# A change to a kernel

A Trainium2 kernel in raw Bass. Each change is traced through the code before it is run; then its result is given, and at the end why.

## The inputs

From the reference program:

~~~python
D_MODEL = 1024
BATCH = 1
SEQ = 512
DEPTH = 2
ATTN_HEADS = 8
ATTN_HEAD_DIM = 64
ATTN_WIDTH = ATTN_HEADS * ATTN_HEAD_DIM
IDX_HEADS = 4
IDX_HEAD_DIM = 64
MAX_TOPK = 256
Q_BLOCK = 128
HGRN_HEADS = 4
HGRN_KEY_DIM = 128
HGRN_VAL_DIM = 128
HGRN_F_WIDTH = HGRN_HEADS * HGRN_KEY_DIM
HGRN_WIDTH = HGRN_HEADS * HGRN_VAL_DIM
HGRN_CHUNK = 64
D_FF = -(-8 * D_MODEL // (3 * 256)) * 256
ROPE_THETA = 10000.0
EPS = 1e-6
IN_WIDTHS = (ATTN_WIDTH, ATTN_WIDTH, ATTN_WIDTH,
             IDX_HEADS * IDX_HEAD_DIM, IDX_HEAD_DIM, IDX_HEADS,
             HGRN_F_WIDTH, HGRN_F_WIDTH, HGRN_WIDTH, HGRN_WIDTH,
             D_MODEL, D_MODEL)
D_IN = sum(IN_WIDTHS)
DEPTH_2 = 1
N_META = 16
GRID_W = 64
HEAD_DIM = 64
A_HEADS = 8
A_KV_HEADS = 2
A_GROUP = A_HEADS // A_KV_HEADS
A_WIDTH = A_HEADS * HEAD_DIM
A_KV_WIDTH = A_KV_HEADS * HEAD_DIM
B_HEADS = 4
B_VDIM = 2 * HEAD_DIM
B_WIDTH = B_HEADS * B_VDIM
MIX_WIDTH = A_WIDTH + B_WIDTH
_drawn_inputs = setup_inputs
def setup_inputs(seed=0):
    out = dict(first_inputs(seed))
    for name, value in second_inputs(seed + 1).items():
        if name != "x":
            out[name + "_2"] = value
    return out
def setup_inputs(seed=0):
    import zlib
    import numpy as np
    out = dict(_drawn_inputs(seed))
    spreads = {}
    factors = {'norm_mix': 4.128,
     'norm_ffn': 3.59,
     'q_norm': 8.0,
     'k_norm': 8.0,
     'hgrn_norm': 8.0,
     'hgrn_lower_bound': 4.838,
     'a_q_norm_g_2': 8.0,
     'a_k_norm_g_2': 8.0,
     'b_lambda_q2_2': 21.706,
     'b_lambda_k2_2': 64.0,
     'meta_tokens_2': 3.763,
     'b_q_norm_g_2': 8.0,
     'b_k_norm_g_2': 8.0,
     'b_lambda_q1_2': 5.399,
     'b_lambda_k1_2': 8.0,
     'b_subln_g_2': 8.0,
     'ffn_norm_g_2': 8.0}
    for name, (base, spread) in spreads.items():
        noise = np.random.default_rng([zlib.crc32(name.encode()), seed]).standard_normal(out[name].shape)
        drawn = base * np.exp(spread * noise) if base else spread * noise
        out[name] = __import__('jax').numpy.asarray(drawn.astype(out[name].dtype))
    for name, factor in factors.items():
        out[name] = (out[name] * factor).astype(out[name].dtype)
    return out
~~~

## The kernel

This version passes the check below. Parts that the changes do not touch are left out, as marked.

~~~python
from contextlib import ExitStack
import numpy as np
import concourse.bass as bass
from concourse import mybir
F32 = mybir.dt.float32
F32R = mybir.dt.float32r
I32 = mybir.dt.int32
ACT = mybir.ActivationFunctionType
ALU = mybir.AluOpType
AX = mybir.AxisListType
P = 128
D = 1024
T = 512
KT = D // P
# ... lines 15 to 22 left out
AH, AD = 8, 64
IH = 4
HH = 4
# ... lines 26 to 32 stand in the diff
BOFF = [0, 128, 384, 768]
BIG = 2.0 ** 63
C_ONES, C_IDENT, C_BLOCK, C_CAUSAL = (P * i for i in range(4))
# ... lines 36 to 42 left out
META = 16
TM = T + META
L2 = LAYERS
GRID = 64
# ... lines 47 to 53 left out
HALVES = (slice(0, HALF), slice(HALF, T))
# ... lines 55 to 67 left out
def weight_plan():
    chunks, tiles, ready, midway = [], [], {}, [0]
    def tile(name, bank, chunk_end=True):
# ... lines 71 to 73 left out
    def first_mixer(l):
        for i, n in enumerate(("ik", "iq0", "iq1", "q0", "q1", "q2", "q3", "k0", "k1", "k2", "k3")):
# ... lines 76 to 129 left out
    bank = dict(tiles)
    seq, before, last, used = {}, {}, {}, [0] * NB
    for n, b in tiles:
        before[n], last[b] = last.get(b), n
        seq[n] = used[b]
        used[b] += not counted_apart(n[1])
# ... lines 136 to 142 stand in the diff
PAIRS_A = 4
STEPS = TB * UNITS
# ... lines 145 to 157 left out
def program(nc, wst, xin, pos, cst, vec, cst2, meta, gates, out):
    chunks, index, ready, bankof, seq, before = weight_plan()
    ctx = ExitStack()
    with ctx:
# ... lines 162 to 176 left out
        WK = 107.25
# ... lines 178 to 182 left out
        iqk = sbt("iqk", WK + 48, 3, T)
# ... lines 184 to 236 left out
        ang, kk, rr, rc = (sbt(f"ang{i}", WK + 2 + 2 * i, T) for i in range(4))
        ps = ctx.enter_context(nc.psum_tensor("ps", [P, 8 * 512], F32))
# ... lines 239 to 245 stand in the diff
            return ps[:, at:at + TM]
        ones, ident, block, causal = (kc[:, P * i:P * i + P] for i in range(4))
        inv = kc[:, C_INV:C_INV + 1]
        eps = small[:, 127:128]
        def sem(name):
            return ctx.enter_context(nc.semaphore(name))
# ... lines 252 to 258 left out
        in_dma = sem("in_dma")
        pos_dma = sem("pos_dma")
        x_dma = [[sem(f"x_dma{half}{i}") for i in range(4)] for half in range(2)]
        cst_dma = sem("cst_dma")
# ... lines 263 to 268 stand in the diff
        sum_done = sem("sum_done")
        ms_done = sem("ms_done")
# ... lines 271 to 275 left out
        sin_ready = sem("sin_ready")
# ... lines 277 to 281 left out
        is_ready = sem("is_ready")
        relu_ready = sem("relu_ready")
        relu_used = sem("relu_used")
# ... lines 285 to 368 left out
        def taken(eng, name):
            l, n = name
            if n.startswith(("wo", "dn")):
                kind, i = n[:2], int(n[2])
                if i in tail(l, kind) and n[-1] != "b":
                    eng.wait_ge(x_half, l + 1)
                else:
                    eng.wait_ge(x_new, 8 * (2 * l + (kind == "dn")) + i + 1)
            elif n.startswith("ph"):
                eng.wait_ge(stage_used, 8 * l + int(n[2:]) + 1)
            elif n[0] == "g" and n[1].isdigit():
                eng.wait_ge(gs_ready, FT * l + int(n[1:]) + 1)
            elif n.startswith("u"):
                eng.wait_ge(act_ready, FT * l + int(n[1:]) + 1)
            else:
                eng.wait_ge(acc_free[bankof[name]], seq[name] + 1)
# ... lines 385 to 394 left out
        def _(eng):
# ... lines 396 to 408 left out
            eng.dma_start(kc[:, P:C_W], cst[:, P:C_W]).then_inc(cst_dma, 16)
# ... lines 410 to 424 left out
        def _(eng):
            rounds = len(chunks) // WSLOTS
            def split(c, s, landed):
                eng.wait_ge(w_dma[s], landed)
                eng.sem_inc(w_seen, 1)
                for i, part in enumerate((slice(0, 512), slice(512, 1024))):
# ... lines 431 to 433 left out
                    eng.tensor_tensor(w_lo[s][:, part], w_raw[s][:, part], w_hi[s][:, part].bitcast(F32), ALU.subtract)\
# ... lines 435 to 460 left out
            for n in range(2, 2 * L2 + 1, 2):
                ahead = index[(n // 2, "ik" if n < 2 * L2 else "qa0")] + 4
# ... lines 463 to 471 left out
        def _(eng):
            step, after = chain(eng, astep)
            eng.dma_start(kc[:, 0:P], cst[:, 0:P]).then_inc(in_dma, 16)
            eng.dma_start(vecs[:, :], vec).then_inc(in_dma, 16)
            eng.preload_act_table_set(LN_EXP)
# ... lines 477 to 490 stand in the diff
            def free(ins, name):
                ins.then_inc(acc_free[bankof[name]], 1)
            def square(n, j, half=None):
# ... lines 494 to 500 left out
                cols = slice(0, T) if half is None else HALVES[half]
# ... lines 502 to 505 left out
            def norm(n):
                squares(n)
                eng.preload_act_table_set(LN_EXP)
# ... lines 509 to 517 left out
            def first_norm():
                behind = {5: (0, 1), 6: (2, 3), 7: (4, 5, 6, 7)}
                first_squares(0, range(KT))
                for half, cols in enumerate(HALVES):
                    r = bank(6 + half, 0, HALF)
                    eng.wait_ge(ms_done, half + 1)
                    after(step(eng.activation(r, r, ACT.Ln, scale=1.0 / D, bias=eps)))
                    eng.activation(r, r, ACT.Exp, scale=-0.5).then_inc(rstd_ready, 1)
# ... lines 526 to 530 left out
            def normalise(n):
                square(n, 7, 0)
                for half, cols in enumerate(HALVES):
                    eng.wait_ge(ms_done, rstd_before(n) + half + 1)
                    after(step(eng.activation(rstd[:, cols], bank(6 + half, 0, HALF), ACT.Ln, scale=1.0 / D, bias=eps)))
                    eng.activation(rstd[:, cols], rstd[:, cols], ACT.Exp, scale=-0.5).then_inc(rstd_ready, 1)
# ... lines 537 to 548 left out
            def norm_behind(n):
# ... lines 550 to 561 left out
                eng.preload_act_table_set(LN_EXP)
                eng.wait_ge(ms_done, rstd_before(n) + 1)
                after(step(eng.activation(rstd[:, :], bank(6), ACT.Ln, scale=1.0 / D, bias=eps)))
                after(step(eng.activation(rstd[:, :], rstd[:, :], ACT.Exp, scale=-0.5)))
# ... lines 566 to 580 left out
            def head_norm_2(r):
# ... lines 582 to 585 left out
                after(step(eng.activation(rrs2[r % 2][:, 0:w], bank(6 + r % 2, 0, w), ACT.Ln, scale=1.0 / AD, bias=eps)))
                eng.activation(rrs2[r % 2][:, 0:w], rrs2[r % 2][:, 0:w], ACT.Exp, scale=-0.5).then_inc(rrs_ready, 1)
            for l in range(LAYERS):
                if l:
                    norm(2 * l)
# ... lines 591 to 596 stand in the diff
                        iw_rows = slice(AD, AD + IH)
                        eng.activation(iwt[iw_rows, :], a[iw_rows, :], ACT.Copy, scale=1.0 / 16).then_inc(iw_ready, 1)
                    free(eng.activation(raw[r % TURNS][:, :], a, ACT.Copy), (l, n))
                    taken(eng, (l, n))
# ... lines 601 to 607 stand in the diff
                def qk_copy(i):
                    r = i + 3
                    n = (l, f"q{i}" if i < 4 else f"k{i - 4}")
                    a = acc(n)
                    if r >= TURNS:
                        eng.wait_ge(rope_done, 11 * l + r - TURNS + 1)
                    free(eng.activation(raw[r % TURNS][:, :], a, ACT.Copy), n)
                    taken(eng, n)
                    exchange(11 * l + r, raw[r % TURNS])
                def qk_square(i):
                    r = i + 3
                    taken(eng, (l, f"q{i}" if i < 4 else f"k{i - 4}"))
# ... lines 620 to 622 left out
                def qk_norm(i):
                    eng.wait_ge(rms_ready, 8 * l + i + 1)
# ... lines 625 to 636 stand in the diff
                    qk_square(i)
                    if i:
# ... lines 639 to 647 left out
                def exps(p, lo, hi):
                    eng.wait_ge(negm_ready, 4 * l + p + 1)
                    for n in range(lo, hi):
                        b, i = n // 2, n % 2
                        x = p_sb[i][:, b, 0:NKEYS[b]]
                        eng.activation(x, x, ACT.Exp, scale=AD ** -0.5, bias=small[:, 8 + n:9 + n],
                                       accum_out=small[:, 32 + n:33 + n]).then_inc(p_exp, 1)
                def turned(p):
                    for b in range(TB):
# ... lines 657 to 659 left out
                        eng.activation(pt_sb[0][:, 0:b + 1, b * P:(b + 1) * P],
                                       bank(TURN_BANKS[b % 2][0], 0, NKEYS[b]).rearrange("p (k q) -> p k q", q=P),
# ... lines 662 to 680 left out
                eng.activation(xf[0], fl, ACT.Exp, scale=-1.0).then_inc(prep_a, 1)
                taken(eng, (l, "hg2"))
                taken(eng, (l, "hg3"))
                eng.wait_ge(prep_v, 2 * l + 1)
                if l:
                    for h in range(HH):
                        k = step(eng.activation(b_sb[:, h, :], xl[0][:, h, :], ACT.Ln,
                                                scale=lbv[3][:, h:h + 1], bias=small[:, 126:127]))
                eng.activation(xf[1], xf[0], ACT.Ln, bias=small[:, 126:127]).then_inc(prep_a, 1)
# ... lines 690 to 693 left out
                eng.activation(fl, fl, ACT.Exp, scale=-1.0).then_inc(prep_a, 1)
# ... lines 695 to 698 left out
                eng.preload_act_table_set(LN_EXP)
                def gate(i):
# ... lines 701 to 705 left out
                    taken(eng, (l, f"gate{i}"))
                    eng.dma_start(gates[g], gt[i % 2][:, :]).then_inc(gate_out[i % 2], 16)
                bl = b_sb[:, :, :].rearrange("p a b -> p (a b)")
                def decay(j):
                    eng.wait_ge(lvd, 9 * l + j)
                    if j <= LEVELS:
# ... lines 712 to 714 left out
                        step(eng.activation(xa, xa, ACT.Exp))
                        eng.activation(xb, bb, ACT.Exp).then_inc(lve, 1)
                    elif j == 8:
                        eng.wait_ge(lv_mm, 8 * l + 7)
                        eng.activation(xf[0], bl, ACT.Exp).then_inc(lve, 1)
                        totals = b_sb[:, :, :].rearrange("p h (n t) -> p (h n) t", t=P)[:, :, P - 1]
                        eng.activation(small[:, 96:112], totals, ACT.Exp).then_inc(et_ready, 1)
                    else:
                        eng.activation(xf[1], xf[1], ACT.Exp).then_inc(lve, 1)
# ... lines 724 to 736 left out
                for h in range(HH):
# ... lines 738 to 756 left out
                    k = step(eng.activation(ors[:, :], bank(6 + h % 2), ACT.Ln, scale=1.0 / P, bias=eps))
                    after(k)
                    eng.activation(ors[:, :], ors[:, :], ACT.Exp, scale=-0.5).then_inc(ors_ready, 1)
                split_y(6)
                split_y(7)
                def fetch(i):
# ... lines 763 to 765 left out
                    elif i == 0:
# ... lines 767 to 784 left out
                        fetch(i + 2)
                if l == LAYERS - 1:
# ... lines 787 to 792 stand in the diff
            eng.wait_ge(mm_ms, 1)
            after(step(eng.activation(small[:, 96:112], bank(7, 0, META), ACT.Ln, scale=1.0 / D, bias=eps)))
            eng.activation(small[:, 96:112], small[:, 96:112], ACT.Exp, scale=-0.5).then_inc(mm_rs, 1)
            eng.wait_ge(lam_sum, 1)
            eng.activation(small[:, 50:52], bank(7, 64, 2), ACT.Exp).then_inc(lam_exp, 1)
            squares(2 * L2)
            eng.preload_act_table_set(LN_EXP)
            normalise(2 * L2)
            eng.dma_start(kc2[:, :], cst2).then_inc(in2_dma, 16)
            for r in range(len(R2_NAMES)):
# ... lines 803 to 814 left out
                taken(eng, n)
# ... lines 816 to 826 left out
            taken(eng, (L2, "vam"))
# ... lines 828 to 834 left out
            def exps(t):
# ... lines 836 to 838 left out
                for i in range(2):
                    s, col = 2 * t + i, 8 * (u % 2) + 2 * b + i
                    eng.wait_ge(nm2_ready, s + 1)
                    eng.activation(pe[u % 2][:, 2 * b + i, :], score_tile(u, i), ACT.Exp,
# ... lines 843 to 854 left out
            def turned_meta(u):
                rows = 2 * META if u < PAIRS_A else META
                eng.wait_ge(tm_ready, u + 1)
                eng.activation(ptm[0:rows, :], bank(6)[0:rows, :], ACT.Copy).then_inc(tm_taken, 1)
# ... lines 859 to 876 left out
            def result_norm(h):
                eng.wait_ge(oms2_ready, h + 1)
                after(step(eng.activation(ors2[:, :], bank(6), ACT.Ln, scale=1.0 / P, bias=eps)))
                eng.activation(ors2[:, :], ors2[:, :], ACT.Exp, scale=-0.5).then_inc(ors2_ready, 1)
# ... lines 881 to 905 left out
        def _(eng):
# ... lines 907 to 910 left out
            eng.wait_ge(in_dma, 32)
            lbv = [small[:, 64 + 4 * i:68 + 4 * i] for i in range(8)]
# ... lines 913 to 915 left out
            def norm(n, between={}):
                g = V_NORM + 8 * n
                for half, cols in enumerate(HALVES):
                    eng.wait_ge(rstd_ready, rstd_before(n) + half + 1)
                    done = tiles_before(n) + 8 * half
                    for j in range(KT + 1):
# ... lines 922 to 926 left out
                        if j:
                            i = j - 1
                            eng.wait_ge(hi_ready, done + i + 1)
                            eng.tensor_tensor(h_lo[:, i, cols], htb[i % 2][:, cols], h_hi[:, i, cols].bitcast(F32),
                                              ALU.subtract).then_inc(h_ready, 1)
# ... lines 932 to 940 left out
                       .then_inc(first_sum, 1)
            def first_norm():
# ... lines 943 to 948 stand in the diff
                            if j >= 2:
                                eng.wait_ge(h_ready, 8 * half + j - 1)
                            eng.scalar_tensor_tensor(bank(4 + j % 2, 0, HALF), x_sb[:, j, cols], vecs[:, j:j + 1],
                                                     bank(6 + half, 0, HALF), ALU.mult, ALU.mult).then_inc(ht_ready, 1)
                        if j:
                            i = j - 1
                            eng.wait_ge(hi_ready, 8 * half + i + 1)
                            eng.tensor_tensor(h_lo[:, i, cols], bank(4 + i % 2, 0, HALF), h_hi[:, i, cols].bitcast(F32),
                                              ALU.subtract).then_inc(h_ready, 1)
                        if half == 0 and j in behind:
                            first_sums(1, behind[j])
            def scaled_rest(n, j):
                g = V_NORM + 8 * n + j
                eng.wait_ge(hi_ready, tiles_before(n) + j + 1)
                eng.scalar_tensor_tensor(h_lo[:, j, :], x_sb[:, j, :], vecs[:, g:g + 1], h_hi[:, j, :].bitcast(F32),
                                         ALU.mult, ALU.subtract).then_inc(h_ready, 1)
            def angles():
                eng.wait_ge(pos_dma, 16)
                after(step(eng.tensor_copy(ang[:, :], posi[:, :])))
                after(step(eng.tensor_scalar(ang[:, :], ang[:, :], inv, None, ALU.mult)))
                magic = 1.5 * 2.0 ** 23
                after(step(eng.tensor_scalar(kk[:, :], ang[:, :], float(1 / (2 * np.pi)), magic, ALU.mult, ALU.add)))
                after(step(eng.tensor_scalar(kk[:, :], kk[:, :], magic, None, ALU.subtract)))
            def reduced_angles():
                c1 = 6.28125
                c2 = float(np.floor((2 * np.pi - c1) * 2 ** 17) / 2 ** 17)
                c3 = float(2 * np.pi - c1 - c2)
# ... lines 976 to 988 stand in the diff
                after(step(eng.tensor_tensor(lbv[2], lbv[2], lbv[4], ALU.mult)))
                after(step(eng.tensor_tensor(lbv[3], lbv[1], lbv[2], ALU.add)))
# ... lines 991 to 1006 stand in the diff
                if j >= 2:
                    eng.wait_ge(sum_done, done + j - 1)
# ... lines 1009 to 1036 left out
            def ffn(l):
                chunk0 = index[(l, "g0")]
                eng.wait_ge(rstd_ready, rstd_before(2 * l + 1) + 1)
                def tile(r, s):
# ... lines 1041 to 1051 left out
                    eng.tensor_tensor(a_lo[:, i, :].rearrange("p o t -> p (o t)"), ft[s][:, :],
                                      a_hi[:, i, :].rearrange("p o t -> p (o t)").bitcast(F32), ALU.subtract)\
# ... lines 1054 to 1057 left out
            def meta_norm():
# ... lines 1059 to 1067 left out
                eng.tensor_tensor(hm_lo[:, :, :], sqm[:, :, :], hm_hi[:, :, :].bitcast(F32), ALU.subtract)\
                   .then_inc(hm_ready, 1)
                eng.wait_ge(lam_exp, 1)
                after(step(eng.tensor_tensor(small[:, 52:53], small[:, 50:51], small[:, 51:52], ALU.subtract)))
                after(step(eng.tensor_scalar(small[:, 52:53], small[:, 52:53], -1.0, -LAM_INIT, ALU.mult, ALU.add)))
                after(step(eng.tensor_scalar(small[:, 53:54], vecs[:, V_SUB:V_SUB + 1], 1.0 - LAM_INIT, None, ALU.mult)))
            def rope_2(r):
                n = R2_NAMES[r]
                taken(eng, (L2, n))
# ... lines 1077 to 1101 left out
                elif n[0] == "k":
# ... lines 1103 to 1138 left out
            def result_lower(u):
                eng.wait_ge(ysp_hi, 8 * L2 + u + 1)
                y = kept[u][:, :] if u < KEPT else bank(7) if u < PAIRS_A else osb2[:, :]
                eng.tensor_tensor(h_lo[:, u, :], y, h_hi[:, u, :].bitcast(F32), ALU.subtract).then_inc(ysp_lo, 1)
# ... lines 1143 to 1146 left out
            for l in range(LAYERS):
                if l:
                    step(eng.tensor_copy(bias_t[:, 0:P], causal))
# ... lines 1150 to 1158 stand in the diff
                    i = r - 3
                    dst = iqk[:, r, :] if r < 3 else q_sb[:, i, :] if i < 4 else k_sb[:, i - 4, :]
                    name = (l, ("ik", "iq0", "iq1")[r] if r < 3 else f"q{i}" if i < 4 else f"k{i - 4}")
                    taken(eng, name)
# ... lines 1163 to 1180 left out
                    if r < 3:
                        rows = slice(0, AD if r == 0 else P)
                        eng.tensor_tensor(dst[rows, :], rope_cos[rows, :], rt2[rows, :], ALU.add).then_inc(rope_done, 1)
# ... lines 1184 to 1193 left out
                for u in range(12):
                    b, h = 1 + u // 4, u % 4
                    nk = NKEYS[b]
                    w = small[:, 16 + 4 * b + h:17 + 4 * b + h]
                    eng.wait_ge(relu_ready, 12 * l + u + 1)
                    if h == 0:
                        ins = eng.tensor_scalar(score[:, b - 1, 0:nk], relu_tile(u, nk), w, None, ALU.mult)
                    else:
                        eng.wait_ge(relu_used, 12 * l + u)
                        ins = eng.scalar_tensor_tensor(score[:, b - 1, 0:nk], relu_tile(u, nk), w,
                                                       score[:, b - 1, 0:nk], ALU.mult, ALU.add)
                    ins.then_inc(relu_used, 1)
                eng.wait_ge(relu_used, 12 * (l + 1))
# ... lines 1207 to 1210 left out
                for i in range(8):
                    for _ in range(2):
                        for b in (1, 2, 3):
                            after(last[b])
                            last[b] = step(eng.max(m8[b], score[:, b - 1, 0:NKEYS[b]]))
                        for b in (1, 2, 3):
                            after(last[b])
                            s = score[:, b - 1, 0:NKEYS[b]]
                            last[b] = step(eng.match_replace(s, m8[b], s, MARK))
                    rope(3 + i)
                for b in (1, 2, 3):
                    after(last[b])
                    k = step(eng.tensor_scalar(bias_t[:, BOFF[b]:BOFF[b] + NKEYS[b]], score[:, b - 1, 0:NKEYS[b]],
                                               -2.0e38, NEG, ALU.is_gt, ALU.mult))
                after(k)
                for p in range(PAIRS_1):
                    if p:
                        eng.wait_ge(t_ready[0], 16 * l + 4 * p)
                    for n in range(8):
                        b, i = n // 2, n % 2
                        nk = NKEYS[b]
                        eng.wait_ge(s_ready, 32 * l + 8 * p + n + 1)
                        eng.tensor_tensor_reduce(p_sb[i][:, b, 0:nk], bank(SCORE_BANKS[b % 2][i], 0, nk),
                                                 bias_t[:, BOFF[b]:BOFF[b] + nk], 1.0, MARK,
# ... lines 1235 to 1239 left out
                    for n in range(8):
                        b, i = n // 2, n % 2
                        x = p_sb[i][:, b, 0:NKEYS[b]]
                        eng.tensor_scalar(x, x, small[:, 40 + n:41 + n], None, ALU.mult).then_inc(p_norm, 1)
                    for b in range(TB):
# ... lines 1245 to 1247 left out
                        eng.tensor_copy(pt_sb[1][:, 0:b + 1, b * P:(b + 1) * P],
                                        bank(TURN_BANKS[b % 2][1], 0, NKEYS[b]).rearrange("p (k q) -> p k q", q=P)).then_inc(t_taken[1], 1)
# ... lines 1250 to 1259 left out
                if l:
                    for h in range(HH):
                        k = step(eng.scalar_tensor_tensor(b_sb[:, h, :], f_sb[:, h, :], lbv[6][:, h:h + 1],
                                                          b_sb[:, h, :], ALU.subtract, ALU.max, reverse0=True))
                    after(k)
                    k = step(eng.tensor_tensor(bf, bf, xf[1], ALU.subtract))
# ... lines 1266 to 1273 left out
                def exponent(j):
# ... lines 1275 to 1285 left out
                    if j <= LEVELS:
# ... lines 1287 to 1289 left out
                        eng.tensor_tensor(halves(x, j)[0], whole, ba, ALU.subtract).then_inc(lvd, 1)
                    elif j == 9:
# ... lines 1292 to 1294 left out
                        eng.tensor_tensor(x.rearrange("p (n t) -> p n t", t=P), tot, b3, ALU.subtract)\
# ... lines 1296 to 1308 left out
                if l:
                    for h in range(HH):
                        k = step(eng.tensor_scalar(f_sb[:, h, :], f_sb[:, h, :], lbv[5][:, h:h + 1], None, ALU.mult))
# ... lines 1312 to 1343 left out
                def lower_y(i):
                    eng.wait_ge(ysp_hi, 8 * l + i + 1)
                    src = ya[:, i, :] if i < 4 else yh[:, i - 4, :]
                    eng.tensor_tensor(h_lo[:, i, :], src, h_hi[:, i, :].bitcast(F32), ALU.subtract).then_inc(ysp_lo, 1)
# ... lines 1348 to 1359 left out
                for i in range(KT):
# ... lines 1361 to 1366 left out
                    taken(eng, (l, f"pa{i}"))
                    taken(eng, (l, f"ph{i}"))
                    eng.tensor_tensor(mt[i % 2][:, :], mt1[:, :], mt2[:, :], ALU.add).then_inc(m_ready, 1)
                    eng.wait_ge(m_top, 8 * l + i + 1)
# ... lines 1371 to 1376 stand in the diff
                add_residual(2 * l + 1, l, "dn")
            norm(2 * L2, second_half(L2 - 1))
# ... lines 1379 to 1404 left out
        def _(eng):
            def begin(name):
                if before[name] is not None:
                    taken(eng, before[name])
# ... lines 1409 to 1419 left out
            def chunk(name):
                c = index[name]
                eng.wait_ge(w_ready, 2 * c + 2)
                return c
            def half_chunk(name):
                c = index[name]
                eng.wait_ge(w_ready, 2 * c + 1)
                return c
            def gemm(name, x_h=h_hi, x_l=h_lo):
                c = half_chunk(name)
                o = begin(name)
                for k in range(KT):
                    if k == KT // 2:
                        chunk(name)
                    m = product(o, *weights(c, k), x_h[:, k, :], x_l[:, k, :], k == 0, k == KT - 1)
                m.then_inc(w_used, 1)
            def gemm_first(names, n):
                cs = [chunk(x) for x in names]
                os = [begin(x) for x in names]
                for half, cols in enumerate(HALVES):
                    for k in range(KT):
# ... lines 1441 to 1443 left out
                        for c, o in zip(cs, os):
                            m = product(o[:, cols], *weights(c, k), h_hi[:, k, cols], h_lo[:, k, cols],
# ... lines 1446 to 1474 stand in the diff
                    for t in range(TB):
                        o = begin((l, f"{n}{t}")) if c4 == 0 else bank(t)
                        for j in range(2):
                            if t == 0 and j == 1:
                                chunk((l, f"{n}{c4}"))
                            k = 2 * c4 + j
                            toks = slice(t * P, (t + 1) * P)
# ... lines 1482 to 1485 left out
                        elif c4 == 3:
# ... lines 1487 to 1489 left out
            def mean_square(n, half=None):
                cols = slice(0, T) if half is None else HALVES[half]
# ... lines 1492 to 1495 left out
                eng.matmul(o, ones, ssum[:, cols], start=True, stop=False)
                eng.wait_ge(sq_ready, squares_before(n) + KT + (1 if half else 0))
                eng.matmul(o, ones, sqb[1][:, cols], start=False, stop=True).then_inc(ms_done, 1)
            def meta_sums():
                eng.wait_ge(mm_sq, 1)
                for j in range(KT):
                    m = eng.matmul(bank(7, 0, META), ones, sqm[:, j, :], start=j == 0, stop=j == KT - 1)
                m.then_inc(mm_ms, 1)
            def lam_sums():
                eng.wait_ge(mm_rs, 1)
                eng.wait_ge(lam_in, 1)
                eng.matmul(bank(7, 64, 2), ones, small[:, 48:50], start=True, stop=True).then_inc(lam_sum, 1)
# ... lines 1508 to 1521 left out
            def ffn(l):
                cs = [chunk((l, n)) for n in ("g0", "u0")]
# ... lines 1524 to 1532 left out
                for n in ("g1", "u1"):
                    gemm((l, n))
# ... lines 1535 to 1537 left out
                for i in range(2 + (FT - 2) // 6 * 6, FT):
                    gemm((l, f"g{i}"))
                    gemm((l, f"u{i}"))
                for n in range(KT - len(tail(l, "dn"))):
                    o = begin((l, f"dn{n}"))
                    for k in range(FT):
                        i = n * FT + k
                        if i % 8 == 0:
                            c = half_chunk((l, f"dn{i // 8}"))
                        elif i % 8 == 4:
                            chunk((l, f"dn{i // 8}"))
# ... lines 1549 to 1553 left out
                        elif k == FT - 1:
# ... lines 1555 to 1559 left out
                for n in tail(l, "dn"):
                    for half, cols in enumerate(HALVES):
                        o = begin((l, f"dn{n}" + ("b" if half else "")))[:, 0:HALF]
                        for k in range(FT):
                            i = n * FT + k
                            c = index[(l, f"dn{i // 8}")] if half else chunk((l, f"dn{i // 8}"))
# ... lines 1566 to 1568 left out
                            if half and i % 8 == 7:
                                m.then_inc(w_used, 1)
                        if not half:
# ... lines 1572 to 1586 stand in the diff
                    if i >= 2:
                        eng.wait_ge(rrs_ready, 8 * l + i - 1)
                    eng.matmul(bank(6 + i % 2), block, rsq[i % 2][:, :], start=True, stop=True).then_inc(rms_ready, 1)
                gemm((l, "q1"))
                eng.wait_ge(iw_ready, l + 1)
                if l == 0:
                    eng.wait_ge(cst_dma, 16)
                rows = slice(AD, AD + IH)
                for t in range(TB):
                    m = eng.transpose(bank(6, IH * t, IH), iwt[rows, t * P:(t + 1) * P], ident[rows, rows])
                m.then_inc(iwt_ready, 1)
                gemm((l, "q2"))
                eng.wait_ge(iwt_ready, 2 * l + 2)
                eng.wait_ge(rope_done, 11 * l + 3)
# ... lines 1601 to 1621 stand in the diff
                    for n in range(8):
                        b, i = n // 2, n % 2
# ... lines 1624 to 1628 left out
                        elif i == 0 and b == 0:
                            for x in ("f3", "v2", "v3"):
                                taken(eng, (l, x))
                        rows = slice(64 * i, 64 * i + 64)
                        eng.matmul(bank(SCORE_BANKS[b % 2][i], 0, NKEYS[b]), q_sb[rows, p, b * P:(b + 1) * P],
                                   k_sb[rows, p, 0:NKEYS[b]], start=True, stop=True).then_inc(s_ready, 1)
                for i in range(4):
                    gemm((l, f"f{i}"))
                eng.wait_ge(rope_done, 11 * (l + 1))
                eng.wait_ge(rrs_ready, 8 * (l + 1))
                def values(p):
# ... lines 1640 to 1643 left out
                    for kb in range(TB):
                        for i in range(2):
                            h, rows = 2 * p + i, slice(64 * i, 64 * i + 64)
                            m = eng.matmul(ps[rows, 512 * 6 + kb * P:512 * 7], v_sb[:, kb, h * AD:(h + 1) * AD],
                                           pt_sb[i][:, kb, kb * P:T], start=kb == 0, stop=kb == TB - 1)
                    m.then_inc(y_ready, 1)
                def transposes(p):
                    for n in range(8):
# ... lines 1652 to 1655 left out
                        elif p and b == 0:
# ... lines 1657 to 1660 left out
                def fill(i):
                    gemm((l, f"hq{i}" if i < 4 else f"hg{i - 4}"))
# ... lines 1663 to 1676 left out
                def level(i):
                    if i == 0:
                        eng.wait_ge(keys_ready, l + 1)
                        eng.wait_ge(hq_ready, l + 1)
                        taken(eng, (l, "hv2"))
                        taken(eng, (l, "hv3"))
# ... lines 1683 to 1688 left out
                    for n in range(16):
                        h, cols = n // TB, slice(n % TB * P, n % TB * P + P)
# ... lines 1691 to 1700 left out
                def gate_step(i):
                    for g in GATE_STEPS[i]:
                        gemm((l, f"gate{g}"))
# ... lines 1704 to 1707 left out
                def o_square(h):
                    eng.wait_ge(osq_ready, 4 * l + h + 1)
                    eng.matmul(bank(6 + h % 2), ones, osq[:, :], start=True, stop=True).then_inc(oms_ready, 1)
# ... lines 1711 to 1737 left out
                def projected(i, half):
                    c = chunk((l, f"pr{i}"))
# ... lines 1740 to 1754 left out
                cs = [chunk((l, f"wo{i}")) for i in range(2)]
# ... lines 1756 to 1762 left out
                for i in range(2, KT):
                    gemm((l, f"wo{i}"), m_hi, m_lo)
# ... lines 1765 to 1780 left out
            for i in range(4):
                gemm((L2, f"qb{i}"))
                for r in ((0, 1), (2, 3), (4,), (5,))[i]:
                    head_sums_2(r)
            for i, n in enumerate(R2_NAMES[8:13]):
                name = (L2, n)
                c, o = chunk(name), begin(name)
# ... lines 1788 to 1795 left out
            c, o = chunk(name), begin(name)
            for t in range(TB):
# ... lines 1798 to 1802 left out
                elif t == 2:
# ... lines 1804 to 1814 left out
            def values_in(n, ks):
# ... lines 1816 to 1819 left out
                toks = slice(n * P, (n + 1) * P)
                o, xh, xl_ = (bank(6 if n else 4), h_hi[:, :, toks], h_lo[:, :, toks]) if n < TB else \
                    (bank(6)[0:META, :], hm_hi, hm_lo)
                for k in ks:
                    c = (half_chunk, chunk)[k % 2]((L2, f"vb{k // 2}"))
# ... lines 1825 to 1830 left out
            def scores_2(t):
# ... lines 1832 to 1837 left out
                for part in (slice(0, T), slice(T, TM)):
                    for i in range(2):
                        rows = slice(64 * i, 64 * i + 64)
# ... lines 1841 to 1877 left out
            def values(u, j):
# ... lines 1879 to 1892 left out
                rows = [slice(64 * i, 64 * i + 64) for i in range(2)]
# ... lines 1894 to 1911 left out
            def o_square_2(h):
                eng.wait_ge(osq2_ready, h + 1)
                eng.matmul(bank(6), ones, osq2[:, :], start=True, stop=True).then_inc(oms2_ready, 1)
# ... lines 1915 to 1949 left out
A_ORDER = np.arange(AH * AD).reshape(2, 4, AD).transpose(1, 0, 2).reshape(-1)
def weight_stream(w_in, w_pa, w_ph, w_out, w_ffn_in, w_ffn_out, w_in_2, w_out_2, w_gate_2, w_up_2, w_down_2):
# ... lines 1952 to 1955 left out
    for c, (l, name) in enumerate(chunks):
# ... lines 1957 to 1962 left out
        elif kind in ("q", "k", "iq"):
# ... lines 1964 to 1966 left out
        elif kind in ("v", "hv", "vb"):
            out[c] = tiles_of(w[2 * P * n:2 * P * (n + 1)], slice(off[kind], off[kind] + 512))
        elif kind in off:
# ... lines 1970 to 1973 left out
        elif kind == "wo":
            rows = np.concatenate([A_ORDER, np.arange(512, 1024)]) if l == L2 else np.arange(1024)
# ... lines 1976 to 2004 left out
def constants_2():
# ... lines 2006 to 2010 left out
    rows, cols = np.floor(t / GRID).astype(np.float32), (np.arange(T) % GRID).astype(np.float32)
# ... lines 2012 to 2060 left out
~~~

## The check

Each version is built for the chip and then run in the instruction-level simulator with its race detector on. The run must end, and the outputs must be finite and agree with the reference within bounds. A version can fail by a data race, a semaphore race, a deadlock, NaN or inf, wrong values, a read of memory that it has not written, or a refusal by the build. The simulator fills memory that was never written with NaN and refuses most reads of bytes that still belong to an earlier tile. The race detector takes semaphore waits and drains, with what follows from them, as order. Queue order serves between TensorE's matmuls and transposes, except in the row-tile case below; on another engine it does not order a compute instruction's write after an earlier compute instruction's read, whatever the distance. It also counts as data races, when nothing orders them, two engines on one PSUM bank and 32-partition quadrant, reads included; two matmuls from different row tiles of one tiling mode into one bank and quadrant; and two Pool instructions in which different Q7 cores both read or both write the same 16 partitions, the cores being counted from each operand's start partition. A wait on an engine's compute instruction covers its earlier compute instructions. Most reads of SBUF or PSUM bytes last written under another tensor's name are refused, padding included.

## Change 1, to the kernel above

~~~diff
--- before.py
+++ after.py
@@ -26,7 +26,7 @@
 WSLOTS = 6
 TURNS = 6
 NB = 8
-WARM = 12
+SINES = "trig_and_small"
 LN_EXP = "natural_log_exp_and_others"
 LEVELS = 7
 NKEYS = [P * (b + 1) for b in range(TB)]
@@ -136,7 +136,8 @@
     index = {n: i for i, n in enumerate(chunks)}
     return chunks, index, ready, bank, seq, before
 PAIRS_1 = AH // 2
-RELU_BANKS = (6, 7, 4)
+RELU_BANKS = (4, 3, 6, 7)
+BEHIND_PAIR = {1: (0, 1), 2: (2, 3), 3: (4, 5), 4: (6,), 5: (7,)}
 SCORE_BANKS = ((3, 7), (1, 2))
 TURN_BANKS = ((1, 2), (4, 5))
 UNITS = 8
@@ -239,7 +240,7 @@
         def bank(b, lo=0, n=512):
             return ps[:, 512 * b + lo:512 * b + lo + n]
         def relu_tile(u, nk):
-            return bank(RELU_BANKS[u % 3], 0, nk)
+            return bank(RELU_BANKS[u % 4], 0, nk)
         rope_cos, rope_sin = bank(4), bank(5)
         def score_tile(u, i):
             at = 0 if i == 0 else 1024 - META + 512 if u < PAIRS_A else 1024
@@ -263,6 +264,7 @@
         first_sq = sem("first_sq")
         first_sum = sem("first_sum")
         tab_done = sem("tab_done")
+        lb_done = sem("lb_done")
         x_new = sem("x_new")
         x_half = sem("x_half")
         sq_ready = sem("sq_ready")
@@ -477,14 +479,15 @@
             lbv = [small[:, 64 + 4 * i:68 + 4 * i] for i in range(8)]
             def tables():
                 eng.wait_ge(tab_done, 1)
-                eng.activation(lbv[1], lbv[1], ACT.Exp).then_inc(tab_done, 1)
-                eng.activation(lbv[2], lbv[2], ACT.Exp).then_inc(tab_done, 1)
-                eng.wait_ge(tab_done, 4)
-                eng.activation(lbv[6], lbv[6], ACT.Ln).then_inc(tab_done, 1)
-                eng.wait_ge(tab_done, 6)
                 eng.activation(sin_t[:, :], rr[:, :], ACT.Sin).then_inc(tab_done, 1)
                 eng.activation(cos_t[:, :], rc[:, :], ACT.Sin).then_inc(tab_done, 1)
                 eng.preload_act_table_set(LN_EXP)
+            def lower_bounds():
+                eng.wait_ge(lb_done, 1)
+                eng.activation(lbv[1], lbv[1], ACT.Exp).then_inc(lb_done, 1)
+                eng.activation(lbv[2], lbv[2], ACT.Exp).then_inc(lb_done, 1)
+                eng.wait_ge(lb_done, 4)
+                eng.activation(lbv[6], lbv[6], ACT.Ln).then_inc(lb_done, 1)
             def acc(name):
                 eng.wait_ge(*complete(name))
                 return bank(bankof[name])
@@ -591,6 +594,7 @@
                     eng.activation(rope_sin, sin_t[:, :], ACT.Copy).then_inc(sin_ready, 1)
                 else:
                     first_norm()
+                    eng.preload_act_table_set(SINES)
                 for r, n in enumerate(("ik", "iq0", "iq1")):
                     a = acc((l, n))
                     if r == 0:
@@ -601,7 +605,7 @@
                     exchange(11 * l + r, raw[r % TURNS])
                 if l == 0:
                     tables()
-                    eng.wait_ge(tab_done, 8)
+                    eng.wait_ge(tab_done, 3)
                     eng.activation(rope_sin, sin_t[:, :], ACT.Copy).then_inc(sin_ready, 1)
                 eng.wait_ge(rope_done, 11 * l + 1)
                 eng.dma_start(iqk[AD:P, 0, :], iqk[0:AD, 0, :]).then_inc(ik_dma, 16)
@@ -625,12 +629,13 @@
                     dst = q_sb[:, i, :] if i < 4 else k_sb[:, i - 4, :]
                     after(step(eng.activation(dst, bank(6 + i % 2), ACT.Ln, scale=1.0 / AD, bias=eps)))
                     eng.activation(dst, dst, ACT.Exp, scale=-0.5).then_inc(rrs_ready, 1)
+                for i in range(2):
+                    qk_copy(i)
                 for u in range(12):
                     nk = NKEYS[1 + u // 4]
                     eng.wait_ge(is_ready, 12 * l + u + 1)
                     eng.activation(relu_tile(u, nk), relu_tile(u, nk), ACT.Relu).then_inc(relu_ready, 1)
-                for i in range(3):
-                    qk_copy(i)
+                qk_copy(2)
                 for i in range(8):
                     if i + 3 < 8:
                         qk_copy(i + 3)
@@ -787,6 +792,8 @@
                     eng.wait_ge(yh_ready, 4 * LAYERS)
                     eng.dma_start(xm[:, :, :], meta.rearrange("p (k t) -> p k t", k=KT)).then_inc(in2_dma, 16)
                 norm_behind(2 * l + 1)
+                if l == 0:
+                    lower_bounds()
                 ffn(l)
             eng.wait_ge(in2_dma, 16)
             eng.activation(sqm[:, :, :], xm[:, :, :], ACT.Square).then_inc(mm_sq, 1)
@@ -943,6 +950,9 @@
                 behind = {7: (1,), 8: (2, 3, 4, 5, 6)}
                 first_sums(0, range(1, KT))
                 for half, cols in enumerate(HALVES):
+                    if half:
+                        eng.wait_ge(cst_dma, 16)
+                        angles()
                     eng.wait_ge(rstd_ready, half + 1)
                     for j in range(KT + 1):
                         if j < KT:
@@ -976,13 +986,13 @@
                 for j, c in enumerate((c1, c2, c3)):
                     after(step(eng.scalar_tensor_tensor(rr[:, :], kk[:, :], -c, rr[:, :] if j else ang[:, :],
                                                         ALU.mult, ALU.add)))
-            def tables():
+            def lower_bounds():
                 lbv = [small[:, 64 + 4 * i:68 + 4 * i] for i in range(8)]
                 b0, b1 = vecs[:, V_LB:V_LB + 4], vecs[:, V_LB + 4:V_LB + 8]
                 after(step(eng.tensor_tensor(lbv[0], b0, b1, ALU.max)))
                 after(step(eng.tensor_tensor(lbv[1], b0, lbv[0], ALU.subtract)))
-                eng.tensor_tensor(lbv[2], b1, lbv[0], ALU.subtract).then_inc(tab_done, 1)
-                eng.wait_ge(tab_done, 3)
+                eng.tensor_tensor(lbv[2], b1, lbv[0], ALU.subtract).then_inc(lb_done, 1)
+                eng.wait_ge(lb_done, 3)
                 after(step(eng.tensor_tensor(lbv[3], lbv[1], lbv[2], ALU.add)))
                 after(step(eng.reciprocal(lbv[4], lbv[3])))
                 after(step(eng.tensor_tensor(lbv[1], lbv[1], lbv[4], ALU.mult)))
@@ -991,16 +1001,17 @@
                 after(step(eng.tensor_tensor(lbv[3], lbv[3], lbv[1], ALU.subtract)))
                 after(step(eng.tensor_scalar(lbv[5], lbv[3], -1.0, 1.0, ALU.mult, ALU.add)))
                 after(step(eng.tensor_scalar(lbv[7], lbv[3], 0.0, NEG, ALU.is_le, ALU.mult)))
-                eng.tensor_scalar(lbv[6], lbv[3], 2.0 ** -60, None, ALU.max).then_inc(tab_done, 1)
-                eng.wait_ge(tab_done, 5)
+                eng.tensor_scalar(lbv[6], lbv[3], 2.0 ** -60, None, ALU.max).then_inc(lb_done, 1)
+                eng.wait_ge(lb_done, 5)
                 after(step(eng.tensor_tensor(lbv[6], lbv[6], lbv[7], ALU.add)))
+            def tables():
                 after(step(eng.tensor_scalar(rr[:, :], rr[:, :], float(np.pi), float(-np.pi), ALU.min, ALU.max)))
                 after(step(eng.tensor_scalar(rc[:, :], rr[:, :], float(np.pi / 2), None, ALU.add)))
                 after(step(eng.tensor_scalar(rr[:, :], rr[:, :], kc[:, C_SIGN:C_SIGN + 1], None, ALU.mult)))
                 after(step(eng.tensor_scalar(kk[:, :], rc[:, :], float(np.pi), float(-2 * np.pi), ALU.is_gt, ALU.mult)))
                 after(step(eng.tensor_tensor(rc[:, :], rc[:, :], kk[:, :], ALU.add)))
                 eng.tensor_scalar(rc[:, :], rc[:, :], float(np.pi), float(-np.pi), ALU.min, ALU.max).then_inc(tab_done, 1)
-                eng.wait_ge(tab_done, 8)
+                eng.wait_ge(tab_done, 3)
             def add_square(n, j):
                 done = sums_before(n)
                 eng.wait_ge(sq_ready, squares_before(n) + j + 1)
@@ -1150,9 +1161,7 @@
                     norm(2 * l, second_half(l - 1))
                 else:
                     first_norm()
-                    eng.wait_ge(cst_dma, 16)
                     step(eng.tensor_copy(bias_t[:, 0:P], causal))
-                    angles()
                     reduced_angles()
                     tables()
                 def rope(r):
@@ -1371,6 +1380,8 @@
                     eng.tensor_tensor(m_lo[:, i, :], mt[i % 2][:, :], m_hi[:, i, :].bitcast(F32), ALU.subtract)\
                        .then_inc(m_split, 1)
                 add_residual(2 * l, l, "wo")
+                if l == 0:
+                    lower_bounds()
                 ffn(l)
                 if l == LAYERS - 1:
                     meta_norm()
@@ -1446,29 +1457,36 @@
                                         k == 0, k == KT - 1)
                             if half and k == KT - 1:
                                 m.then_inc(w_used, 1)
-            def gemm_start(a, b):
-                names = (a, b)
+            def keep_busy(n, w):
+                for i in range(n):
+                    eng.matmul(bank(7, 0, w), ones, ones[:, 0:w], start=True, stop=True)
+            def gemm_start(names):
+                eng.wait_ge(in_dma, 32)
+                keep_busy(12, P)
                 eng.wait_ge(first_sum, KT - 1)
                 eng.matmul(bank(6, 0, HALF), ones, sq0[0][:, 0, :], start=True, stop=True).then_inc(ms_done, 1)
+                keep_busy(5, P)
                 for half, cols in enumerate(HALVES):
                     steps = [(n, k) for n in names for k in range(KT)] if half == 0 else \
                         [(n, k) for k in range(KT) for n in names]
                     for n, k in steps:
                         if half == 0 and k == 0:
-                            half_chunk(n)
-                        elif half == 0 and k == KT // 2:
-                            chunk(n)
-                            if n == b:
+                            if n == names[2]:
                                 eng.wait_ge(first_sq, 2 * KT)
                                 eng.matmul(bank(7, 0, HALF), ones, sq0[1][:, 1, :], start=True, stop=False)
                                 eng.wait_ge(first_sum, 2 * KT - 3)
                                 eng.matmul(bank(7, 0, HALF), ones, sq0[1][:, 0, :], start=False, stop=True)\
                                    .then_inc(ms_done, 1)
+                            half_chunk(n)
+                        elif half == 0 and k == KT // 2:
+                            chunk(n)
                         eng.wait_ge(h_ready, 8 * half + k + 1)
                         m = product(bank(bankof[n])[:, cols], *weights(index[n], k), h_hi[:, k, cols], h_lo[:, k, cols],
                                     k == 0, k == KT - 1)
                         if half and k == KT - 1:
                             m.then_inc(w_used, 1)
+                        if half == 0 and n == names[0]:
+                            keep_busy(1, 64)
             def gemm_tokens(l, n, then=None):
                 for c4 in range(4):
                     c = half_chunk((l, f"{n}{c4}"))
@@ -1572,15 +1590,10 @@
                             m.then_inc(acc_ready, 1)
             for l in range(LAYERS):
                 if l == 0:
-                    eng.wait_ge(in_dma, 32)
-                    for i in range(WARM):
-                        eng.matmul(bank(7, 0, P), ones, ones, start=True, stop=True)
-                    gemm_start((l, "ik"), (l, "iq0"))
-                    for n in ("iq1", "q0"):
-                        gemm((l, n))
+                    gemm_start([(l, n) for n in ("ik", "iq0", "iq1")])
                 else:
                     gemm_first([(l, n) for n in ("ik", "iq0", "iq1")], 2 * l)
-                    gemm((l, "q0"))
+                gemm((l, "q0"))
                 def head_sums(r):
                     i = r - 3
                     eng.wait_ge(rsq_ready, 8 * l + i + 1)
@@ -1601,21 +1614,24 @@
                 eng.wait_ge(ik_dma, 16 * (l + 1))
                 c = chunk((l, "q3"))
                 q3 = begin((l, "q3"))
-                for u in range(12):
-                    b, h = 1 + u // 4, u % 4
-                    rows = slice(64 * (h % 2), 64 * (h % 2) + 64)
-                    if u >= 3:
-                        eng.wait_ge(relu_used, 12 * l + u - 2)
-                    eng.matmul(relu_tile(u, NKEYS[b]), iqk[rows, 1 + h // 2, b * P:(b + 1) * P],
-                               iqk[rows, 0, 0:NKEYS[b]], start=True, stop=True).then_inc(is_ready, 1)
-                    if u in range(2, 2 + KT):
-                        k = u - 2
+                taken(eng, (l, "q0"))
+                for j in range(6):
+                    if j >= 2:
+                        eng.wait_ge(relu_used, 12 * l + 2 * j - 2)
+                    for u in (2 * j, 2 * j + 1):
+                        b, h = 1 + u // 4, u % 4
+                        rows = slice(64 * (h % 2), 64 * (h % 2) + 64)
+                        eng.matmul(relu_tile(u, NKEYS[b]), iqk[rows, 1 + h // 2, b * P:(b + 1) * P],
+                                   iqk[rows, 0, 0:NKEYS[b]], start=True, stop=True).then_inc(is_ready, 1)
+                    for k in BEHIND_PAIR.get(j, ()):
                         m = product(q3, *weights(c, k), h_hi[:, k, :], h_lo[:, k, :], k == 0, k == KT - 1)
                         if k == KT - 1:
                             m.then_inc(w_used, 1)
-                eng.wait_ge(relu_used, 12 * (l + 1))
+                eng.wait_ge(relu_used, 12 * l + 10)
                 for i in range(4):
                     gemm((l, f"k{i}"))
+                    if i == 0:
+                        eng.wait_ge(relu_used, 12 * (l + 1))
                     head_sums(3 + i)
                 gemm_tokens(l, "v", lambda c4: head_sums(7 + c4))
                 def scores(p):
~~~

### Trace

1. Hunks in order.
- Constants: `WARM` goes, `SINES` comes; `RELU_BANKS` becomes `(4, 3, 6, 7)`, indexed by `u % 4`; `BEHIND_PAIR` is new.
- Semaphore `lb_done` is new.
- ACT: `tables` keeps the two Sin activations; `lower_bounds` takes the Exp, Exp, Ln on `small` columns 64..95. A preload of `SINES` follows `first_norm`; the wait on `tab_done` drops from 8 to 3.
- ACT: `qk_copy(0)` and `qk_copy(1)` move before the relus; `lower_bounds` runs before `ffn(0)`.
- DVE: `angles` moves to the start of half 1 of `first_norm`; `tables` is split; `lower_bounds` runs after `add_residual(0, ...)`.
- PE: `keep_busy` writes bank 7; `gemm_start` takes three names; the indexer scores run in six pairs with `q3` behind them; `k0` starts at `relu_used` 12l+10.

2. `tab_done`: DVE increments to 1 after rc. ACT `wait_ge(tab_done, 1)` then gives 2 and 3. DVE and ACT wait for 3. The last Sin brings 3, and nothing printed still asks for 8. An unseen waiter would be in left-out lines.

3. `lb_done`: DVE 1; ACT waits 1 and gives 2, 3; DVE waits 3, works, gives 4; ACT waits 4, Ln gives 5; DVE waits 5. Each threshold has one possible meeting increment. The increment to 1 sits on the write of lbv[2], after lbv[1] was waited with `after(step(...))`, so both Exp inputs are covered.

4. Does layer 0 read the lower bounds before they exist? The printed readers, lbv[3] in the ACT Ln, lbv[6] in `scalar_tensor_tensor` and lbv[5] in `tensor_scalar`, stand under `if l:`. They run in layer 1, after both engines passed `lower_bounds`. ACT's read of lbv[3] is covered by its wait for 4. Printed `small` columns elsewhere are 8..15, 16..47, 48..53, 96..112, 126 and 127, clear of 64..95.

5. Can the late `lower_bounds` deadlock? DVE reaches it after `add_residual(0)`, ACT after `norm_behind(1)`. DVE waits there for ACT, so ACT must not need anything from DVE's `ffn(0)` inside `norm_behind`. Its printed waits are on `ms_done`, fed by PE from squares. `ffn` on DVE starts by waiting for `rstd_ready`, which is ACT's product, so dependence runs the right way. The tail of `norm_behind` is left out.

6. Table sets: the Sin pair ran without a preload before; `SINES` only loads early. The Trainium skill says cheap functions such as copy are in every set, so the three copies between are served. It does not name `trig_and_small`; an invalid string would be a build refusal, but no printed line shows it invalid.

7. `angles` inside `first_norm`. It reads `kc` column C_INV after `wait_ge(cst_dma, 16)` and posi after `pos_dma`. Results ang and kk are closed by `after(step(...))` before `reduced_angles` reads them. The causal copy to `bias_t` also follows the `cst_dma` wait. Could that DMA itself wait on half 1? Its printed issue is `eng.dma_start(kc[:, P:C_W], ...)`; the lines before it are left out.
Bytes: ang, kk, rr, rc lie at WK+2 to WK+10 KiB. The write now precedes the DVE's wait for `rstd_ready` 2, so it is no longer ordered after PE's read of `sq0[1]`. If that buffer shared those bytes, it would race. Its placement is left out, so this stays open, without evidence of overlap.

8. `gemm_start`, half 0. `in_dma` 32 covers `ones`. Twelve matmuls write bank 7, then `first_sum` 7, the bank 6 sum, `ms_done` 1, five more on bank 7. The steps are ik k=0..7, each followed by a 64-column matmul on bank 7, then iq0, then iq1. Before iq1 k=0 PE waits `first_sq` 16, starts the bank 7 group, waits `first_sum` 13 and closes it. Does a keep_busy clear that group's bits? `n == names[0]` restricts it to ik, which ended sixteen products earlier. DVE in half 0 reads bank 6 and writes banks 4 and 5; ACT touches bank 7 only after `ms_done` 2. No printed access collides.

9. Deadlock around those sums: ik and iq0 need `h_ready` 8 at most. DVE gives 8 in its half 0 loop at j=8, then runs `first_sums(1, (2..6))`: 7 + 1 + 5 = 13, exactly `2 * KT - 3`. ACT's squares do not need iq1. DVE then does `angles` and waits for `rstd_ready` 2, which follows `ms_done` 2. The chain is acyclic. Half 1 issues k outer, names inner; w_used rises for ik, iq0, iq1 in order. Each start in half 1 clears bits of a bank whose half 0 group is closed. Three chunks fit in six slots.

10. Table handshake against PE: ACT copies ik, iq0, iq1 before `tables`. These need `h_ready` 16, which DVE supplies before waiting on `tab_done`. No cycle.

11. Relu tiles. u=0: bank 4, rows 0..63; u=1: bank 3, rows 64..127; u=2: bank 6; u=3: bank 7. Since h%2 equals u%2, banks 4 and 6 always see the lower row tile, banks 3 and 7 the upper. Concurrent row tiles therefore use separate banks, as the Trainium skill's PSUM page demands.
Reuse: j=2 (u=4,5) waits `relu_used` 12l+2, covering u=0,1; j=3 waits 12l+4, covering u=2,3; j=5 (u=10,11) waits 12l+8, covering u=6,7. Each wait is exact.

12. First use of each bank. Bank 4 was rope_cos for r<3: PE waited `rope_done` 11l+3. Bank 6 held the upper-row iwt transposes: `iwt_ready` 2l+2 is waited. Bank 7's statistics were consumed before `h_ready` reached the values PE waited for. Bank 3: `taken(eng, (l, "q0"))` implies q0 lives there, though the plan is partly hidden; it waits ACT's freeing copy. The bank cycle 0..3 would make q3 bank 2 and k0 bank 3.

13. Is q0's copy available before PE waits? ACT runs `qk_copy(0)` before any `is_ready` wait, and its acc wait is met by the earlier q0 gemm. `qk_copy(1)` needs q1, also issued earlier. Rows r=3,4 are below TURNS=6, so neither waits on rope. Had these stayed behind the relus, PE and ACT would block; the move prevents it.

14. q3 behind pairs: j=1 gives k 0,1; j=2 gives 2,3; j=3 gives 4,5; j=4 gives 6; j=5 gives 7. All eight appear once, with one `w_used`.

15. After the pairs, `relu_used` 12l+10 covers u=9, the last in bank 3, so k0 may write it. u=10 and u=11 hold banks 6 and 7 until `relu_used` 12(l+1), waited before `head_sums(3)` writes bank 6. ACT then runs `qk_copy(2)`, `qk_copy(3)` and square 0, all complete without that head sum. DVE and ACT meet on one tile only through `relu_ready`.

16. Weighing: the printed waits, counts and banks all agree. The riskiest new access is u=1's matmul into accumulator bank 3, closed by `taken(eng, (l, "q0"))`, with `relu_used` 12l+10 closing k0's return. Residual risk lies in the hidden placement of `ang` relative to `sq0` and in the tail of `norm_behind`. The forecast is that the version passes; failing that, a data race on the early `angles` writes is likeliest.

Verdict before the run: it passes the check (chance of passing: 72 in 100).

### Result

The version passed the check. It also gave the right result on a Trainium2 chip.

## Why change 1 passed

A near version failed with a data race:

~~~text
RaceCondition: Single-core race (core 0)
READ(sin_t_71) without proper synchronization with prior op WRITE(sin_t_71) which is Activation instruction #49, but this READ is only synchronized with Activation instructions through #46.
Prior Instruction I-1059 : ACT Activation wait:S[tab_done]>=1 out=[dt.float32@sin_t_71_set:[[512, 128], [1, 512]]] in=[dt.float32@ang2_189_set:[[512, 128], [1, 512]], 0, 1, 0] func=ActivationFunctionType.Sin  update:S[tab_done]++1
Current Instruction I-1062 : ACT Activation out=[dt.float32@ps_set+2560:[[4096, 128], [1, 512]]] in=[dt.float32@sin_t_71_set:[[512, 128], [1, 512]], 0, 1, 0] func=ActivationFunctionType.Copy  update:S[sin_ready]++1
~~~

From that version to this one:

~~~diff
--- before.py
+++ after.py
@@ -606,4 +606,5 @@
                 if l == 0:
                     tables()
+                    eng.wait_ge(tab_done, 3)
                     eng.activation(rope_sin, sin_t[:, :], ACT.Copy).then_inc(sin_ready, 1)
                 eng.wait_ge(rope_done, 11 * l + 1)
~~~

The easiest place to break was ACT reading its own result. In layer 0, `tables()` writes `sin_t` with a Sin activation, and a later line copies `sin_t` into `rope_sin`. The change renumbers `tab_done`: DVE's last `rc` write gives 1, the `sin_t` Sin gives 2, the `cos_t` Sin gives 3. The old count was 8, because the lower-bound steps shared the semaphore, and the old `eng.wait_ge(tab_done, 8)` protected the same copy.

The new `eng.wait_ge(tab_done, 3)` stands directly before the copy. A wait on an engine's compute instruction covers its earlier compute instructions, so 3 means both Sins have finished.

The near version lacks only that line. Its message names the pair: I-1059, the Sin activation that writes `sin_t_71`, and I-1062, the Copy that reads it. The Copy was synchronized only through Activation #46, while the write is #49. The deciding rule, shown by the message, is that ACT's program order alone does not order this read after that write; a semaphore wait does. The other new orders also hold: `taken(eng, (l, "q0"))`, the pair waits on `relu_used`, and `lb_done` running 1 to 5. The check passed, and a separate chip run gave the right result.

The trace in hindsight. The forecast was right. Step 2 counted `tab_done` correctly and placed ACT's wait at 3, but never tied it to the copy's read of `sin_t`; step 16 named bank 3 as riskiest instead. Steps 11 to 15 close the score banks.

Step 4 is false in "96..112": the printed slice `small[:, 96:112]` covers columns 96 to 111. Its "16..47" is also too wide, because the weights `16 + 4 * b + h` start at b = 1 and so at column 20; columns 64 to 95 stay clear either way. Step 6 is false in "the three copies between": four Copy activations are printed there, the `iwt` one at r == 0 and the three into `raw`. Step 8 is false in "ended sixteen products earlier": between ik's last `keep_busy` and the bank 7 sum stand the eight product calls of iq0.

The pass settles, for the check, the doubts about `ang` over `sq0`, the name in `SINES` and the tail of `norm_behind`. Steps 5, 7 and 12 rested partly on left-out lines; the q0 and k0 banks were inferred.

To carry over. When a change splits a semaphore's sequence and renumbers its waits, recount each increment and check that an engine reading its own earlier output, as ACT does with `sin_t`, still waits for the increment of that write or of a later compute instruction of that engine, or has an explicit drain in between.
